# A change to a kernel

A Trainium2 kernel in Tile. Each change is traced through the code before it is run; then its result is given, and at the end why.

## The inputs

From the reference program:

~~~python
D_MODEL = 1024
BATCH = 1
SEQ = 256
DEPTH = 2
N_A_LAYERS = DEPTH // 2
N_B_LAYERS = DEPTH - N_A_LAYERS
N_SUBLAYERS = 3
GLA_HEADS = 4
GLA_DK = D_MODEL // 2 // GLA_HEADS
GLA_DV = D_MODEL // GLA_HEADS
GLA_GATE_RANK = 16
GLA_TAU = 16.0
GLA_CHUNK = 64
MLA_HEADS = 8
QK_NOPE = 128
QK_ROPE = 64
V_HEAD = 128
KV_LORA = 256
Q_LORA = 384
ROPE_THETA = 10000.0
Q_BLOCK = 128
D_FF = 2816
EPS = 1e-6
MAX_POS_OFFSET = 1024
kernel_name = 'gla_mla_yoco_hybrid'
_drawn_inputs = setup_inputs
def setup_inputs(seed: int = 0) -> dict:
    key = jax.random.key(seed)
    ks = jax.random.split(key, 24)
    D = D_MODEL
    f32 = jnp.float32
    def w(k, shape, fan_in):
        return jax.random.normal(k, shape, f32) * fan_in ** -0.5
    def gain(k, shape):
        return 1.0 + 0.1 * jax.random.normal(k, shape, f32)
    def bias(k, shape):
        return 0.01 * jax.random.normal(k, shape, f32)
    gla_in_cols = 2 * GLA_HEADS * GLA_DK + 2 * GLA_HEADS * GLA_DV + GLA_GATE_RANK
    offsets = jax.random.randint(ks[2], (BATCH, 1), 0, MAX_POS_OFFSET, dtype=jnp.int32)
    return {
        'x': jax.random.normal(ks[0], (BATCH, SEQ, D), f32),
        'c': jax.random.normal(ks[1], (BATCH, D), f32),
        'positions': offsets + jnp.arange(SEQ, dtype=jnp.int32)[None, :],
        'cond_w': w(ks[3], (DEPTH, D, 3 * N_SUBLAYERS * D), D),
        'cond_b': bias(ks[4], (DEPTH, 3 * N_SUBLAYERS * D)),
        'norm_g': gain(ks[5], (DEPTH, N_SUBLAYERS, 2, D)),
        'ffn_w_gu': w(ks[6], (DEPTH, 2, D, 2 * D_FF), D),
        'ffn_w_down': w(ks[7], (DEPTH, 2, D_FF, D), D_FF),
        'gla_w_in': w(ks[8], (N_A_LAYERS, D, gla_in_cols), D),
        'gla_w_gate_up': w(ks[9], (N_A_LAYERS, GLA_GATE_RANK, GLA_HEADS * GLA_DK), GLA_GATE_RANK),
        'gla_b_gate': 0.1 * jax.random.normal(ks[10], (N_A_LAYERS, GLA_HEADS * GLA_DK), f32),
        'gla_g_out': gain(ks[11], (N_A_LAYERS, GLA_DV)),
        'gla_w_out': w(ks[12], (N_A_LAYERS, GLA_HEADS * GLA_DV, D), GLA_HEADS * GLA_DV),
        'kv_g_in': gain(ks[13], (D,)),
        'kv_cond_w': w(ks[14], (D, 2 * D), D),
        'kv_cond_b': bias(ks[15], (2 * D,)),
        'mla_w_kv_a': w(ks[16], (D, KV_LORA + QK_ROPE), D),
        'mla_g_kv': gain(ks[17], (KV_LORA,)),
        'mla_w_kv_b': w(ks[18], (KV_LORA, MLA_HEADS * (QK_NOPE + V_HEAD)), KV_LORA),
        'mla_w_dq': w(ks[19], (N_B_LAYERS, D, Q_LORA), D),
        'mla_g_q': gain(ks[20], (N_B_LAYERS, Q_LORA)),
        'mla_w_uq': w(ks[21], (N_B_LAYERS, Q_LORA, MLA_HEADS * (QK_NOPE + QK_ROPE)), Q_LORA),
        'mla_w_out': w(ks[22], (N_B_LAYERS, MLA_HEADS * V_HEAD, D), MLA_HEADS * V_HEAD),
    }
def setup_inputs(seed=0):
    import zlib
    import numpy as np
    out = dict(_drawn_inputs(seed))
    spreads = {}
    factors = {'kv_cond_b': 8.0, 'mla_g_q': 4.422}
    for name, (base, spread) in spreads.items():
        noise = np.random.default_rng([zlib.crc32(name.encode()), seed]).standard_normal(out[name].shape)
        drawn = base * np.exp(spread * noise) if base else spread * noise
        out[name] = __import__('jax').numpy.asarray(drawn.astype(out[name].dtype))
    for name, factor in factors.items():
        out[name] = (out[name] * factor).astype(out[name].dtype)
    return out
~~~

## The kernel

This version passes the check below. Parts that the changes do not touch are left out, as marked.

~~~python
from contextlib import ExitStack
import heapq
import numpy as np
import concourse.bass as bass
import concourse.tile as tile
from concourse import mybir
from concourse._compat import with_exitstack
F32 = mybir.dt.float32
F32R = mybir.dt.float32r
BF16 = mybir.dt.bfloat16
U8 = mybir.dt.uint8
I32 = mybir.dt.int32
AF = mybir.ActivationFunctionType
ALU = mybir.AluOpType
AX = mybir.AxisListType
P = 128
D = 1024
KT = D // P
NFF = 11
EPS = 1e-6
NEG = -3.0e38
TAU = 16.0
FFN, GLA, MLA = 0, 1, 2
SUBS = [(0, 0, FFN), (0, 1, GLA), (0, 2, FFN), (1, 0, FFN), (1, 1, MLA), (1, 2, FFN)]
LAGS = [10.2799, 7.2443, 9.4799, 6.9606, 4.9599, -4.7389]
CAPS = [32, 28, 26, 31, 30, 31]
CHAIN = -2.2125
SPLIT = [-2.0349, 10.708, -3.7217, -4.1519, 3.4987, -4.2215]
LOAD = 4.1553
SPANS = [74.4236, 65.0, 142.1562, 97.1863, 50.9282, 86.2791]
COND = 18.33
KV_SHIFT = 12.14
AT_ONCE = -1000.0
OPENING = -940.0
PATIENCE = 0.405
NW, NRAW, NCRAW = 34, 4, 4
class Op:
    __slots__ = ("idx", "eng", "fn", "cost", "preds", "succ", "left", "ready", "key", "tiles", "first",
                 "start", "end", "cap", "urgent", "prev", "table", "banks")
class Order:
    LATENCY = {
        "dma": {"scalar": 2.0, "vector": 5.0, "tensor": 1.0},
        "tensor": {"tensor": 0.0, "scalar": 0.2, "vector": 0.2},
        "scalar": {"tensor": 0.27, "scalar": 0.15, "vector": 0.145},
        "vector": {"tensor": 0.256, "scalar": 0.17, "vector": 0.13, "gpsimd": 0.2},
        "gpsimd": {"vector": 0.06},
        "loads": {"vector": 3.0},
    }
    TABLE = {AF.Exp: 1, AF.Ln: 2, AF.Silu: 3, AF.Sin: 4}
    WRITES = ("out", "accum_out", "ap", "dst")
    def __init__(self, tc):
        self.tc, self.nc = tc, tc.nc
        self.ops = []
        self.h = 0
        self.pos = [0.0, 0.0]
        self.off = None
        self.at = None
        self.shift = 0.0
        self.sub = 0
        self.task = None
        self.cap = None
        self.along = self.queue = None
        self.last = {}
        self.hist = {}
        self.tags = {}
        self.tile_tag = {}
        self.tile_ops = {}
    def tile(self, pool, shape, dt, name, tag, bufs):
        t = pool.tile(list(shape), dt, name=name, tag=tag, bufs=bufs)
        self.tags[tag] = bufs
        self.tile_tag[t.tensor.name] = tag
        return t
    class Engine:
        def __init__(self, order, name):
            self.order, self.name = order, name
        def __getattr__(self, method):
            return lambda *args, **kw: self.order.note(self.name, method, args, kw)
    def engine(self, name):
        return Order.Engine(self, name)
    @staticmethod
    def region(ap):
        dims = list(ap.ap)
        step = dims[0][0]
        lo = ap.offset % step if step else ap.offset
        hi = lo + sum(s * (n - 1) for s, n in dims[1:] if s > 0) + 1
        p0 = ap.offset // step if step else 0
        if str(ap.space).endswith(bass.MemoryType.PSUM):
            lo, hi = lo // 512 * 512, -(-hi // 512) * 512
        return p0, p0 + dims[0][1], lo, hi
    def cost(self, eng, method, outs, ins, kw):
        o = outs[0]
        n = 1
        for d in o.shape[1:]:
            n *= d
        psum = any(str(i.space).endswith(bass.MemoryType.PSUM) for i in ins)
        if method == "dma_start":
            src = kw["in_"]
            return max(0.1, n * o.shape[0] * 4 / 360e3)
        if eng == "tensor":
            if method == "transpose":
                return 0.109
            if ins[0].dtype == F32R:
                return n / 2400.0 + 0.003 if n >= 256 else 0.213
            return max(n, 64) * 4 / 2400.0 + 0.005
        if eng == "scalar":
            ptr = sum(1 for k in ("scale", "bias") if isinstance(kw.get(k), bass.AP))
            return 0.833e-3 * n + (0.05 if psum else 0.092) + 0.093 * ptr + (0.09 if "accum_out" in kw else 0.0)
        if eng == "gpsimd":
            return (0.464 + 0.165 * (n - 1)) if kw.get("op") == ALU.pow else 0.05 + 1e-3 * n
        ptr = 0.06 if any(isinstance(kw.get(k), bass.AP) for k in ("scalar", "scalar1", "scalar2")) \
            and (method == "tensor_scalar" or not psum) and method != "tensor_tensor_reduce" else 0.0
        if method in ("tensor_copy", "tensor_scalar", "memset") and not psum \
                and not str(o.space).endswith(bass.MemoryType.PSUM) and n > 1:
            return 0.521e-3 * n + 0.068 + ptr
        if method == "tensor_reduce":
            n = 1
            for d in ins[0].shape[1:]:
                n *= d
        if psum and method in ("tensor_reduce", "tensor_tensor", "copy_predicated"):
            return 1.042e-3 * n + 0.068
        return 1.042e-3 * n + ptr + (0.125 if psum else 0.068) + (0.07 if method == "tensor_tensor_reduce" else 0.0)
    def note(self, eng, method, args, kw):
        nc = self.nc
        names = {"matmul": ("out", "lhsT", "rhs"), "memset": ("ap", "constant")}.get(method, ("out", "in_"))
        kw = dict(zip(names, args), **kw)
        outs = [v for k, v in kw.items() if k in self.WRITES and isinstance(v, bass.AP)]
        ins = [v for k, v in kw.items() if k not in self.WRITES and isinstance(v, bass.AP)]
        op = Op()
        op.idx = len(self.ops)
        op.eng = {"sync": "dma", "gpsimd": "loads"}[eng] if method == "dma_start" else eng
        op.fn = lambda: getattr(getattr(nc, eng), method)(**kw)
        op.table = self.TABLE.get(kw.get("func")) if eng == "scalar" else None
        op.cost = self.cost(eng, method, outs, ins, kw)
        h = self.h
        if self.at is not None:
            op.key = self.at
        else:
            op.key = self.pos[h] + LAGS[self.sub] * h + self.shift
            if eng == "tensor":
                self.pos[h] += op.cost
        if self.off is not None:
            op.key += self.off
        elif op.eng in ("dma", "loads"):
            op.key += LOAD
        elif eng != "tensor":
            op.key += CHAIN
        op.urgent = self.off is None or self.off == AT_ONCE
        op.cap = self.cap
        op.preds, op.tiles, op.first, op.prev, op.banks = {}, [], [], None, set()
        seen = set()
        for aps, write in ((ins, False), (outs, True)):
            for ap in aps:
                if str(ap.space).endswith(bass.MemoryType.DRAM):
                    continue
                name = ap.tensor.name
                r = self.region(ap)
                if eng != "tensor" and str(ap.space).endswith(bass.MemoryType.PSUM):
                    op.banks.update((name, b) for b in range(r[2], r[3], 512))
                hist = self.hist.setdefault(name, [])
                keep = []
                for e in hist:
                    (q, qr, qw) = e
                    if qr[0] < r[1] and r[0] < qr[1] and qr[2] < r[3] and r[2] < qr[3] and q is not op:
                        if write or qw:
                            op.preds[q.idx] = q
                        if write and r[0] <= qr[0] and qr[1] <= r[1] and r[2] <= qr[2] and qr[3] <= r[3]:
                            continue
                    keep.append(e)
                keep.append((op, r, write))
                self.hist[name] = keep
                if name in self.tile_tag and name not in seen:
                    seen.add(name)
                    if name not in self.tile_ops:
                        self.tile_ops[name] = 0
                        op.first.append(name)
                    self.tile_ops[name] += 1
                    op.tiles.append(name)
        if self.along is not None:
            self.tile_ops[self.along] = 0
            op.first.append(self.along)
        if method == "memset" and outs[0].tensor.name in self.tile_tag and self.ops:
            q = self.ops[-1]
            op.preds[q.idx] = q
        if self.queue is not None:
            q = self.last.get(self.queue)
            if q is not None:
                op.preds.setdefault(q.idx, q)
                op.prev = q
            self.last[self.queue] = op
        op.succ = []
        for q in op.preds.values():
            q.succ.append(op)
        op.left = len(op.preds)
        op.ready = 0.0
        self.ops.append(op)
    @staticmethod
    def latency(a, b):
        if b.eng in ("dma", "loads"):
            return 1.25
        if a.eng == "dma" and a.key < OPENING:
            return 1.0
        return Order.LATENCY[a.eng].get(b.eng, 0.2)
    def issue(self):
        engines = ("tensor", "scalar", "vector", "gpsimd", "dma", "loads")
        free = dict.fromkeys(engines, 0.0)
        pending = {e: [] for e in engines}
        avail = {e: [] for e in engines}
        slots = {t: [0.0] * n for t, n in self.tags.items()}
        wait = {t: [] for t in self.tags}
        left = dict(self.tile_ops)
        last = dict.fromkeys(left, 0.0)
        for op in self.ops:
            if op.left == 0:
                heapq.heappush(pending[op.eng], (0.0, op.key, op.idx, op))
        order = []
        table = None
        bank = {}
        while True:
            best = None
            for e in engines:
# ... lines 221 to 224 left out
                else:
                    continue
                if best is None or t < best[0]:
                    best = (t, e)
            if best is None:
                break
            t, e = best
            while pending[e] and pending[e][0][0] <= t + 1e-9:
                _, k, i, op = heapq.heappop(pending[e])
                heapq.heappush(avail[e], (k, i, op))
            if not avail[e]:
                continue
            free[e] = t
# ... lines 238 to 240 left out
            for n in op.first:
                tag = self.tile_tag[n]
                need[tag] = need.get(tag, 0) + 1
            for tag, c in need.items():
                s = slots[tag]
                c += max(0, self.tags[tag] - op.cap) if op.cap is not None and tag == "w" else 0
                if len(s) < c:
                    blocked = (tag, None)
# ... lines 249 to 252 left out
            if blocked:
                if blocked[1] is None:
                    wait[blocked[0]].append(op)
                else:
                    heapq.heappush(pending[e], (blocked[1], k, i, op))
                continue
            after = 0.0
            for b in op.banks:
                q = bank.get(b)
                if q is not None and q.eng != e:
                    after = max(after, q.end + self.latency(q, op))
            if after > t + 1e-9:
                heapq.heappush(pending[e], (after, k, i, op))
                continue
            if op.cost > 0.5 and not op.urgent:
                soon = [p for p in pending[e] if p[3].urgent and p[0] <= t + PATIENCE]
                if soon:
                    heapq.heappush(avail[e], (k, i, op))
# ... lines 271 to 273 left out
            for n in op.first:
                slots[self.tile_tag[n]].pop(0)
            if op.table is not None and op.table != table:
                table, t = op.table, t + 1.28
            op.start, op.end = t, t + op.cost
            free[e] = op.end
            for b in op.banks:
                bank[b] = op
            order.append(op)
            for n in op.tiles:
                left[n] -= 1
                tag = self.tile_tag[n]
                first = 1.25 if tag in ("raw", "craw") else 0.27
                last[n] = max(last[n], op.end + (2.0 if e == "dma" else first))
                if left[n] == 0:
                    tag = self.tile_tag[n]
                    slots[tag].append(last[n])
                    slots[tag].sort()
                    for w in wait[tag]:
                        heapq.heappush(pending[w.eng], (max(w.ready, last[n]), w.key, w.idx, w))
                    wait[tag] = []
            for q in op.succ:
                q.left -= 1
                q.ready = max(q.ready, op.end + (0.0 if q.prev is op else self.latency(op, q)))
                if q.left == 0:
                    heapq.heappush(pending[q.eng], (q.ready, q.key, q.idx, q))
        if len(order) != len(self.ops):
            stuck = {t: len(w) for t, w in wait.items() if w}
            raise RuntimeError(f"no order: {len(order)} of {len(self.ops)} issued, waiting {stuck} at {t:.1f}")
        order.sort(key=lambda o: (o.start, o.idx))
        place = {o.idx: i for i, o in enumerate(order)}
        assert all(place[i] < place[o.idx] for o in order for i in o.preds)
        self.end = max(o.end for o in order)
        prev = {}
        for op in order:
            ins = op.fn().ins
            for tag in {self.tile_tag[n] for n in op.first}:
                if tag in prev and prev[tag].engine != ins.engine:
                    self.tc.add_manual_dep(
# ... lines 313 to 316 left out
class Pair:
    def __init__(self, banks):
        self.banks = banks
    def __getitem__(self, at):
        rows, cols = at
        n = cols.start // 512
        return self.banks[n][rows, cols.start - 512 * n:cols.stop - 512 * n]
def _cody_waite():
    two_pi = 2.0 * np.pi
    parts, rest = [], two_pi
    for _ in range(3):
        m, e = np.frexp(rest)
        part = np.ldexp(np.floor(m * 256.0) / 256.0, e)
        parts.append(float(np.float32(part)))
        rest -= part
    parts.append(float(np.float32(rest)))
    return parts
@with_exitstack
def trunk_kernel(ctx: ExitStack, tc: tile.TileContext, a: dict, out: bass.AP):
    order = Order(tc)
    class nc:
        vector, scalar, tensor = order.engine("vector"), order.engine("scalar"), order.engine("tensor")
        gpsimd, sync = order.engine("gpsimd"), order.engine("sync")
    PSUM = bass.MemoryType.PSUM
    const = ctx.enter_context(tc.tile_pool(name="const", bufs=1))
    pool = ctx.enter_context(tc.tile_pool(name="pool", bufs=1))
    small = ctx.enter_context(tc.tile_pool(name="small", bufs=8))
    psum = ctx.enter_context(tc.tile_pool(name="psum", bufs=2, space=PSUM))
    def wtile(name, dt=F32, shape=(P, 1024)):
        return order.tile(pool, shape, dt, name, "w", NW)
    def raw_tile(tag="raw", bufs=NRAW):
        return order.tile(pool, [P, 1024], F32, tag, tag, bufs)
    def yt():
        return Pair([order.tile(psum, [P, 512], F32, "y", f"y{order.h}", 2) for _ in range(2)])
    def ut():
        return order.tile(psum, [P, 512], F32, "u", f"u{order.h}", 1)
    def tt():
        return order.tile(psum, [P, 512], F32, "t", f"t{order.h}", 1)
    def st(n=8, name="st"):
        return order.tile(small, [P, n], F32, name, f"s{n}", 12)
    warm = const.tile([P, 8], F32, name="warm")
    nc.vector.memset(warm, 0.0)
    nc.scalar.activation(out=warm, in_=warm, func=AF.Silu)
    order.at = -2000.0
    x_sb = [const.tile([P, D], F32, name=f"x{h}") for h in range(2)]
    cact = const.tile([P, D], F32, name="cact")
    crow = const.tile([8, P], F32, name="crow")
    nc.sync.dma_start(out=crow, in_=a["c"].rearrange("o (k p) -> (o k) p", k=8))
    nc.sync.dma_start(out=x_sb[0], in_=a["x"][0])
    NCOL = a["cols"].shape[1]
    cols = const.tile([P, NCOL], F32, name="cols")
    for o, n in ((0, 24), (144, 16)):
        nc.gpsimd.dma_start(out=cols[:, o:o + n], in_=a["cols"][:, o:o + n])
    order.at = -900.0
    for o, n in ((24, 120), (160, NCOL - 160)):
        nc.sync.dma_start(out=cols[:, o:o + n], in_=a["cols"][:, o:o + n])
    order.at = None
    for o in [72 * l + 24 * b + 8 for l in range(2) for b in range(3)] + [248]:
        nc.vector.tensor_scalar(out=cols[:, o:o + 8], in0=cols[:, o:o + 8], scalar1=1.0, scalar2=None, op0=ALU.add)
    C_CB, C_NG, C_KB, C_KG, C_GO, C_GQ, C_GKV = 0, 144, 240, 256, 264, 266, 269
    ident = const.tile([P, P], F32, name="ident")
    nc.gpsimd.memset(ident, 1.0)
    nc.gpsimd.affine_select(out=ident, in_=ident, pattern=[[-1, P]], compare_op=ALU.is_equal,
                            fill=0.0, base=0, channel_multiplier=1)
    junks = [const.tile([P, D], BF16, name=f"junk{i}") for i in range(2)]
    mhalf = const.tile([P, 8], F32, name="mhalf")
    nc.gpsimd.memset(mhalf, -0.5)
    epsilon = const.tile([P, 1], F32, name="epsilon")
    nc.vector.memset(epsilon, EPS)
    def busy(t, n):
        for i in range(n):
            nc.tensor.matmul(t[:, i % 4 * P:(i % 4 + 1) * P], ident, ident, start=True, stop=True)
    t = tt()
    busy(t, 6)
    nc.tensor.transpose(out=t[:, 0:8], in_=crow, identity=ident[0:8, 0:8])
    ccol = const.tile([P, 8], F32, name="ccol")
    nc.scalar.activation(out=ccol, in_=t[:, 0:8], func=AF.Silu)
    for b in range(2):
        t = tt() if b == 0 else ut()
        for i in range(4):
            c = 4 * b + i
            nc.tensor.transpose(out=t[:, i * P:(i + 1) * P], in_=ccol[:, c:c + 1].broadcast_to([P, P]), identity=ident)
        nc.scalar.copy(out=cact[:, b * 512:(b + 1) * 512], in_=t)
    busy(yt().banks[0], 5)
    L = {}
    def late_constants():
        tril = L["tril"] = const.tile([P, P], F32, name="tril")
        after = L["after"] = const.tile([P, P], F32, name="after")
        ind = L["ind"] = const.tile([P, 2], F32, name="ind")
        nc.gpsimd.memset(tril, 1.0)
        nc.gpsimd.affine_select(out=tril, in_=tril, pattern=[[1, P]], compare_op=ALU.is_ge,
                                fill=0.0, base=0, channel_multiplier=-1)
        nc.gpsimd.memset(tril[0:64, 64:128], 0.0)
        nc.gpsimd.memset(after, 1.0)
        nc.gpsimd.affine_select(out=after, in_=after, pattern=[[-1, P]], compare_op=ALU.is_gt,
                                fill=0.0, base=0, channel_multiplier=1)
        nc.gpsimd.memset(after[64:128, 0:64], 0.0)
        nc.gpsimd.memset(ind, 0.0)
        nc.gpsimd.memset(ind[0:64, 0:1], 1.0)
        nc.gpsimd.memset(ind[64:128, 1:2], 1.0)
        for name, m in (("tril_r", tril), ("after_r", after)):
            L[name] = const.tile([P, P], F32R, name=name)
            nc.vector.tensor_copy(out=L[name], in_=m)
        keep = L["keep"] = const.tile([P, 4, P], U8, name="keep")
        for h in range(4):
            nc.vector.tensor_copy(out=keep[:, h, :], in_=tril)
        causal = L["causal"] = const.tile([P, P], F32, name="causal")
        nc.gpsimd.memset(causal, 0.0)
        nc.gpsimd.affine_select(out=causal, in_=causal, pattern=[[-1, P]], compare_op=ALU.is_ge,
                                fill=NEG, base=0, channel_multiplier=1)
        wgate = L["wgate"] = const.tile([P, 512], F32, name="wgate")
        nc.gpsimd.memset(wgate, 0.0)
        nc.sync.dma_start(out=wgate[0:17, :], in_=a["gate_w"])
    cos_sb, sin_sb = [], []
    def rope_tables():
        invf = const.tile([P, 32], F32, name="invf")
        nc.sync.dma_start(out=invf, in_=a["inv_freq"].to_broadcast([P, 32]))
        c1, c2, c3, c4 = _cody_waite()
        magic = 12582912.0
        big = 4096.0
        for h in range(2):
            pi = st(1, "posi").bitcast(I32)
            nc.sync.dma_start(out=pi, in_=a["pos"][h])
            pf = st(1, "posf")
            nc.vector.tensor_copy(out=pf, in_=pi)
            r = const.tile([P, 32], F32, name=f"rot{h}")
            nc.vector.tensor_scalar(out=r, in0=invf, scalar1=pf, scalar2=None, op0=ALU.mult)
            k = const.tile([P, 32], F32, name=f"rotk{h}")
            for mul in (big, 1.0):
                nc.vector.tensor_scalar(out=k, in0=r, scalar1=float(1.0 / (2.0 * np.pi * mul)),
                                        scalar2=magic, op0=ALU.mult, op1=ALU.add)
                nc.vector.tensor_scalar(out=k, in0=k, scalar1=magic, scalar2=None, op0=ALU.subtract)
                for cc in (c1, c2, c3, c4):
                    nc.vector.scalar_tensor_tensor(out=r, in0=k, scalar=-cc * mul, in1=r,
                                                   op0=ALU.mult, op1=ALU.add)
            pi_f = float(np.nextafter(np.float32(np.pi), np.float32(0)))
            nc.vector.tensor_scalar(out=r, in0=r, scalar1=pi_f, scalar2=-pi_f, op0=ALU.min, op1=ALU.max)
            sn = const.tile([P, 32], F32, name=f"sin{h}")
            cs = const.tile([P, 32], F32, name=f"cos{h}")
            nc.scalar.activation(out=sn, in_=r, func=AF.Sin)
            nc.scalar.activation(out=k, in_=r, func=AF.Abs)
            nc.vector.tensor_scalar(out=k, in0=k, scalar1=-1.0, scalar2=float(np.pi / 2),
                                    op0=ALU.mult, op1=ALU.add)
            nc.scalar.activation(out=cs, in_=k, func=AF.Sin)
            cos_sb.append(cs)
            sin_sb.append(sn)
    cache = {}
    def split(src, width, name):
        hi = wtile(f"{name}h", F32R, (P, width))
        lo = wtile(f"{name}l", F32R, (P, width))
        order.off, order.cap = SPLIT[order.sub], CAPS[order.sub]
        order.along, order.queue = lo.tensor.name, "split"
        nc.scalar.copy(out=hi, in_=src)
        order.along = order.queue = None
        nc.vector.tensor_tensor(out=lo, in0=src, in1=hi, op=ALU.subtract)
        order.off = order.cap = None
        return hi, lo
    def weights(key, src, widths):
        if key not in cache:
            got = []
            for t, w in enumerate(widths):
                raw = raw_tile()
                order.queue = "load"
                nc.sync.dma_start(out=raw[:, :w], in_=src[t])
                order.queue = None
                got.append(split(raw[:, :w], w, "w"))
            cache[key] = got
        return cache.pop(key) if order.h else cache[key]
    def mm3(dst, xh, xl, wh, wl, first, last):
        nc.tensor.matmul(dst, xh, wh, start=first, stop=False)
        nc.tensor.matmul(dst, xh, wl, start=False, stop=False)
        nc.tensor.matmul(dst, xl, wh, start=False, stop=last)
    mods = {}
    ready = {}
    def cond_pair(key, src, dests, first=None):
        if key not in mods:
            mods[key] = const.tile([P, 16 if key == "kv" else 24], F32, name=f"mods_{key}")
        for t, (dc, bc) in enumerate(dests):
            v = raw_tile("craw", NCRAW)
            was = order.at
            if first is not None:
                order.at = first + t
            nc.sync.dma_start(out=v, in_=src[t])
            order.at = was
            nc.vector.tensor_tensor_reduce(out=v, in0=v, in1=cact, scale=1.0, scalar=cols[:, bc:bc + 1],
                                           op0=ALU.mult, op1=ALU.add, accum_out=mods[key][:, dc:dc + 1])
    def times_gain(key, j, n, g):
        m = mods[key][:, 8 + j:8 + j + n]
        nc.vector.tensor_tensor(out=m, in0=m, in1=cols[:, g + j:g + j + n], op=ALU.mult)
    def cond_ss(s):
        layer, sub, _ = SUBS[s]
        o = C_CB + layer * 72 + sub * 24
        g = C_NG + (layer * 3 + sub) * 16
        for j in range(8):
            yield lambda j=j: cond_pair(s, a["cond"][layer, sub * 12 + j], [(j, o + j), (8 + j, o + 8 + j)])
        def fin():
            times_gain(s, 0, 8, g)
            ready[("ss", s)] = (mods[s][:, 8:16], mods[s][:, 0:8])
        yield fin
    def cond_kv():
        for j in range(8):
            yield lambda j=j: cond_pair("kv", a["kv_cond"][j], [(j, C_KB + j), (8 + j, C_KB + 8 + j)])
        def fin():
            times_gain("kv", 0, 8, C_KG)
            ready["kv"] = (mods["kv"][:, 8:16], mods["kv"][:, 0:8])
        yield fin
# ... lines 523 to 545 left out
    def conditioning(tasks, span):
        start = order.pos[0]
        for i, task in enumerate(tasks):
            order.at, order.off = start + span * i / len(tasks), COND
            order.task = (start, i / len(tasks))
            task()
        order.task = None
        order.at = order.off = None
    def rstd(dst, ss, n=1):
        v = st(n, "var")
        nc.vector.tensor_scalar(out=v, in0=ss, scalar1=EPS, scalar2=None, op0=ALU.add)
        nc.gpsimd.tensor_tensor(out=dst, in0=v, in1=mhalf[:, :n], op=ALU.pow)
    def x_rstd(x):
        s2 = st(2, "ss2")
        for n in range(2):
            c = slice(n * 512, (n + 1) * 512)
            nc.scalar.activation(out=junks[order.h][:, c], in_=x[:, c], func=AF.Square, scale=1.0 / 32.0,
                                 accum_out=s2[:, n:n + 1])
        v = st(1, "var")
        nc.vector.tensor_scalar(out=v, in0=s2[:, 0:1], scalar1=s2[:, 1:2], scalar2=EPS, op0=ALU.add, op1=ALU.add)
        r = st(1, "rs")
        nc.gpsimd.tensor_tensor(out=r, in0=v, in1=mhalf[:, :1], op=ALU.pow)
        return r
    def post(h, y, gp, dst=None):
# ... lines 570 to 575 left out
        for n in range(2):
            c = slice(n * 512, (n + 1) * 512)
            nc.vector.scalar_tensor_tensor(out=x[:, c], in0=z[:, c], scalar=r, in1=x[:, c],
                                           op0=ALU.mult, op1=ALU.add)
            if dst is not None:
                nc.sync.dma_start(out=dst[:, c], in_=x[:, c])
    HL = 2
    XS = 2
    HI = [0, 1]
    def to_hilo(src32, hi, lo, act=False):
        if act:
            nc.scalar.copy(out=hi, in_=src32)
        else:
            nc.vector.tensor_copy(out=hi, in_=src32)
        nc.vector.tensor_tensor(out=lo, in0=src32, in1=hi, op=ALU.subtract)
    def pre(h, mod, keep=False):
# ... lines 592 to 601 left out
        for b in range(2):
# ... lines 603 to 606 left out
            for i in range(4):
                c = 4 * b + i
                if b == 0:
                    nc.scalar.activation(out=h32[:, c, :], in_=t[:, i * P:(i + 1) * P], func=AF.Identity,
                                         scale=sc[:, c:c + 1], bias=sh[:, c:c + 1])
                else:
# ... lines 613 to 622 left out
    def transposed(src, n, hi, lo, gain=None):
        for b in range((n + 3) // 4):
            cs = range(4 * b, min(4 * b + 4, n))
            t = tt()
            for i, c in enumerate(cs):
                nc.tensor.transpose(out=t[:, i * P:(i + 1) * P], in_=src[:, c * P:(c + 1) * P], identity=ident)
            if gain is None:
                w = len(cs) * P
                nc.scalar.copy(out=hi[:, 4 * b:4 * b + len(cs), :], in_=t[:, :w])
                nc.vector.tensor_tensor(out=lo[:, 4 * b:4 * b + len(cs), :], in0=t[:, :w],
                                        in1=hi[:, 4 * b:4 * b + len(cs), :], op=ALU.subtract)
            else:
                for i, c in enumerate(cs):
                    nc.scalar.activation(out=hi[:, c, :], in_=t[:, i * P:(i + 1) * P], func=AF.Copy,
                                         scale=gain(c))
                    nc.vector.scalar_tensor_tensor(out=lo[:, c, :], in0=t[:, i * P:(i + 1) * P],
                                                   scalar=gain(c), in1=hi[:, c, :],
                                                   op0=ALU.mult, op1=ALU.subtract)
    def project_out(key, name, src_hi, src_lo, y):
        for j in range(4):
            ws = weights((key, j), a[name][j], [1024, 1024])
            for t in range(2):
                k = 2 * j + t
                for n in range(2):
                    c = slice(n * 512, (n + 1) * 512)
                    mm3(y[:, c], src_hi[:, k, :], src_lo[:, k, :], ws[t][0][:, c], ws[t][1][:, c],
                        k == 0, k == KT - 1)
    NS = 4
    first = {}
    class Sides:
        def __init__(self, tiles, h):
            self.tiles, self.h = tiles, h
        def __getitem__(self, at):
            k = at[1]
            return self.tiles[k // 4][:, k % 4, self.h, :]
    def start():
        o = C_CB
        both = (P, 4, 2, P)
        xT = [wtile("xT", F32, both) for _ in range(2)]
        def normed(h):
            order.h = h
            xs = wtile("xs")
            v, r = st(1, "var"), st(1, "rs")
            order.at = (-600.0, -580.0)[h]
            nc.vector.tensor_tensor_reduce(out=xs, in0=x_sb[h], in1=x_sb[h], scale=1.0 / D, scalar=epsilon,
                                           op0=ALU.mult, op1=ALU.add, accum_out=v)
            nc.gpsimd.tensor_tensor(out=r, in0=v, in1=mhalf[:, :1], op=ALU.pow)
            for b in range(2):
                c = slice(b * 512, (b + 1) * 512)
                if h == 0:
                    nc.scalar.activation(out=xs[:, c], in_=x_sb[h][:, c], func=AF.Copy, scale=r)
                else:
                    nc.vector.tensor_scalar(out=xs[:, c], in0=x_sb[h][:, c], scalar1=r, scalar2=None, op0=ALU.mult)
            order.at = None
            for b in range(2):
                t = tt() if b == 0 else ut()
                for i in range(4):
                    c = 4 * b + i
                    nc.tensor.transpose(out=t[:, i * P:(i + 1) * P], in_=xs[:, c * P:(c + 1) * P], identity=ident)
                order.at = (-595.0, -575.0)[h]
                nc.scalar.copy(out=xT[b][:, :, h, :], in_=t.rearrange("p (i k) -> p i k", i=4))
                order.at = None
            order.h = 0
        hi = [wtile("hhi", F32R, both) for _ in range(2)]
        lo = [wtile("hlo", F32R, both) for _ in range(2)]
        h32 = [wtile("h32", F32, both) for _ in range(2)]
        hh = [(Sides(hi, h), Sides(lo, h)) for h in range(2)]
        us = []
        m = None
        for k in range(KT):
            if k == 0:
                normed(0)
                order.at = -590.0
            cond_pair(0, a["cond"][0, k], [(k, o + k), (8 + k, o + 8 + k)], -1000.0 + 10 * k)
            times_gain(0, k, 1, C_NG)
            order.at = None
            w = []
            for p in range(2):
                raw = raw_tile()
                order.queue = "load"
                order.at = -1000.0 + 10 * k + 4 + p
                nc.sync.dma_start(out=raw, in_=a["w_start"][k, p])
                order.queue = None
                order.at = (-574.0, -560.0)[p] if k == 0 else None
                w.append(split(raw, 1024, "w"))
                order.at = None
            if k == 0:
                order.at = -995.5
                nc.sync.dma_start(out=x_sb[1], in_=a["x"][1])
                order.at = None
                normed(1)
                for h in range(2):
                    order.h = h
                    y = yt()
                    us.append([ut(), tt(), y.banks[0], y.banks[1]])
                order.h = 0
                order.pos[1] = order.pos[0]
                m = mods[0]
            b, e = k // 4, k % 4
            for h in range(2):
# ... lines 723 to 725 left out
                for dst in (hi, h32):
                    nc.scalar.activation(out=dst[b][:, e, h], in_=xT[b][:, e, h], func=AF.Identity,
                                         scale=m[:, 8 + k:9 + k], bias=m[:, k:k + 1])
                nc.vector.tensor_tensor(out=lo[b][:, e, h], in0=h32[b][:, e, h], in1=hi[b][:, e, h],
# ... lines 730 to 744 left out
    def gated(u, sg=None):
        if sg is None:
            sg = order.tile(pool, [P, 256], F32, "sg", "sg", 3)
        nc.scalar.activation(out=sg, in_=u[:, 0:256], func=AF.Silu)
        nc.vector.tensor_tensor(out=sg, in0=u[:, 256:512], in1=sg, op=ALU.mult)
        return sg
    def ffn(h, s, hh):
        layer, sub, _ = SUBS[s]
        f = 0 if sub == 0 else 1
        hi, lo = hh
        y = yt()
        def down(j, sg):
            ghi = order.tile(pool, [P, 2, P], F32R, "ghi", "ghi", 2)
            glo = order.tile(pool, [P, 2, P], F32R, "glo", "glo", 2)
            transposed(sg, 2, ghi, glo)
            ws = weights(("dn", s, j), a["w_dn"][(layer * 2 + f) * NFF + j], [1024, 1024])
            for n in range(2):
                for t in range(2):
                    c = slice(n * 512, (n + 1) * 512)
                    mm3(y[:, c], ghi[:, t, :], glo[:, t, :], ws[t][0][:, c], ws[t][1][:, c],
                        j == 0 and t == 0, j == NFF - 1 and t == 1)
        due = []
        for j in range(NFF):
            if (h, j) in first:
                due.append((j, first.pop((h, j))))
            else:
                u = ut()
                for q in range(2):
                    ws = weights(("gu", s, j, q), a["w_gu"][((layer * 2 + f) * NFF + j) * 2 + q], [1024, 1024])
                    for t in range(2):
                        wh = ws[t][0].rearrange("p (k n) -> p k n", k=2)
                        wl = ws[t][1].rearrange("p (k n) -> p k n", k=2)
                        for e in range(2):
                            k = q * 4 + t * 2 + e
                            mm3(u, hi[:, k, :], lo[:, k, :], wh[:, e, :], wl[:, e, :], k == 0, k == KT - 1)
                due.append((j, gated(u)))
            while len(due) > 1 or due and j == NFF - 1:
                down(*due.pop(0))
        return y
    states = {}
    def gla(h, s, hh):
        hi, lo = hh
        def column(idx, widths_k, n):
            u = ut()
            k = 0
            for pi, piece in enumerate(a["gla_in"][idx]):
                ws = weights(("gin", idx, pi), piece, [kk * n for kk in widths_k[pi]])
                for (wh, wl), kk in zip(ws, widths_k[pi]):
                    wh = wh.rearrange("p (k n) -> p k n", k=kk)
                    wl = wl.rearrange("p (k n) -> p k n", k=kk)
                    for e in range(kk):
                        mm3(u[:, :n], hi[:, k, :], lo[:, k, :], wh[:, e, :], wl[:, e, :], k == 0, k == KT - 1)
                        k += 1
            return u
# ... lines 799 to 801 left out
        gl = order.tile(small, [P, P], F32, "gl", "gl", 2)
        nc.gpsimd.memset(gl[:, 16:P], 0.0)
        nc.gpsimd.memset(gl[:, 16:17], 1.0)
        nc.vector.tensor_copy(out=gl[:, 0:16], in_=u[:, 0:16])
        nc.scalar.copy(out=v[:, 0:256], in_=u[:, 16:272])
# ... lines 807 to 810 left out
        glT = order.tile(small, [P, P], F32, "glT", "glT", 2)
        nc.vector.tensor_copy(out=glT, in_=t[:, 0:P])
        z = tt()
        nc.tensor.matmul(z, glT, L["wgate"], start=True, stop=True)
# ... lines 815 to 817 left out
        la, az = la2[:, 0:512], la2[:, 512:1024]
        nc.scalar.activation(out=az, in_=z, func=AF.Abs)
        nc.vector.tensor_scalar(out=la, in0=z, scalar1=0.0, scalar2=1.0 / TAU, op0=ALU.min, op1=ALU.mult)
        nc.scalar.activation(out=az, in_=az, func=AF.Exp, scale=-1.0)
# ... lines 822 to 829 left out
        def summed(dst, mask):
            nc.tensor.matmul(dst, mask, lah, start=True, stop=False)
            nc.tensor.matmul(dst, mask, lal, start=False, stop=True)
# ... lines 833 to 843 left out
            nc.tensor.matmul(dec_ps[:, 2 * hd:2 * hd + 2], la[:, hd * P:(hd + 1) * P], L["ind"], start=True, stop=True)
# ... lines 845 to 929 left out
    def rope(dst, src, cs, sn, nh):
        cb = cs.rearrange("p (o d) -> p o d", o=1).broadcast_to([P, nh, 32])
        sb = sn.rearrange("p (o d) -> p o d", o=1).broadcast_to([P, nh, 32])
        t = wtile("rt", F32, (P, 2, nh, 32))
        x1, x2 = src[:, :, 0:32], src[:, :, 32:64]
        nc.vector.tensor_tensor(out=dst[:, :, 0:32], in0=x1, in1=cb, op=ALU.mult)
        nc.vector.tensor_tensor(out=t[:, 0], in0=x2, in1=sb, op=ALU.mult)
        nc.vector.tensor_tensor(out=dst[:, :, 32:64], in0=x1, in1=sb, op=ALU.mult)
        nc.vector.tensor_tensor(out=t[:, 1], in0=x2, in1=cb, op=ALU.mult)
        nc.vector.tensor_tensor(out=dst[:, :, 0:32], in0=dst[:, :, 0:32], in1=t[:, 0], op=ALU.subtract)
        nc.vector.tensor_tensor(out=dst[:, :, 32:64], in0=dst[:, :, 32:64], in1=t[:, 1], op=ALU.add)
    def mla_kv(h, xn):
# ... lines 942 to 953 left out
        kvs["krT", h] = const.tile([P, 2, P], F32, name=f"krT{h}")
# ... lines 955 to 1001 left out
    def mla(h, s, hh):
# ... lines 1003 to 1015 left out
        nc.scalar.copy(out=cq, in_=u[:, 0:384])
        nc.scalar.activation(out=junks[order.h][:, 0:384], in_=cq, func=AF.Square, accum_out=s1)
        v1 = st(1, "msq")
        nc.vector.tensor_scalar(out=v1, in0=s1, scalar1=1.0 / 384.0, scalar2=EPS, op0=ALU.mult, op1=ALU.add)
        r = st(1, "rsq")
        nc.gpsimd.tensor_tensor(out=r, in0=v1, in1=mhalf[:, :1], op=ALU.pow)
        nc.vector.tensor_scalar(out=cq, in0=cq, scalar1=r, scalar2=None, op0=ALU.mult)
        qhi = wtile("qhi", F32R, (P, 3, P))
        qlo = wtile("qlo", F32R, (P, 3, P))
        transposed(cq, 3, qhi, qlo, gain=lambda c: cols[:, C_GQ + c:C_GQ + c + 1])
        qn_ps = yt()
        for k in range(3):
            ws = weights(("uqn", k), [a["uq_n"][k]], [1024])
# ... lines 1029 to 1059 left out
        for g in range(2):
            pr = wtile("pr", F32, (P, 4, nk))
            for gg in range(nb):
# ... lines 1063 to 1079 left out
                for i in range(per):
                    nc.scalar.activation(out=pr[:, gg * per + i, :], in_=sv[:, i, :], func=AF.Exp, scale=scale,
                                         bias=mx[:, i:i + 1], accum_out=sm[:, i:i + 1])
                nc.vector.reciprocal(out=sm[:, :per], in_=sm[:, :per])
# ... lines 1084 to 1095 left out
                for kb in range(nb):
                    nc.tensor.matmul(o[:, i * P:(i + 1) * P], kvs["v", kb][:, hd * P:(hd + 1) * P], pT[:, kb, i, :],
                                     start=(kb == 0), stop=(kb == nb - 1))
            nc.scalar.copy(out=ohi[:, 4 * g:4 * g + 4, :], in_=o)
            nc.vector.tensor_tensor(out=olo[:, 4 * g:4 * g + 4, :], in0=o, in1=ohi[:, 4 * g:4 * g + 4, :],
                                    op=ALU.subtract)
        y = yt()
        project_out("mout", "mla_out", ohi, olo, y)
        return y
    def half(h):
        order.h = h
        for s, (layer, sub, kind) in enumerate(SUBS):
            order.sub = s
            if h == 0:
                tasks = list(cond_gate(s))
                if s + 1 < len(SUBS):
                    tasks += cond_ss(s + 1)
                if s == 3:
                    tasks += cond_kv()
                conditioning(tasks, SPANS[s])
                if s == 0:
                    late_constants()
                if s == 2:
                    rope_tables()
            if s == 0:
                hh = begin[h]
            else:
                hh, xn = pre(h, ready[("ss", s)], s == 3)
                if s == 3:
                    kv_x = xn
            if kind == MLA:
                order.shift = KV_SHIFT
                mla_kv(h, kv_x)
                order.shift = 0.0
            y = {FFN: ffn, GLA: gla, MLA: mla}[kind](h, s, hh)
            post(h, y, ready[("gp", s)], out[h] if s == len(SUBS) - 1 else None)
    begin = start()
    half(0)
    half(1)
    order.issue()
def _pieces(w, kts, col0, n):
    k = w.shape[0] // P
    v = w[:, col0:col0 + n].reshape(k, P, n).transpose(1, 0, 2)
    res, o = [], 0
    for kk in kts:
        res.append(np.ascontiguousarray(v[:, o:o + kk]).reshape(P, kk * n))
        o += kk
    return res
def _halves(v):
    return np.ascontiguousarray(np.swapaxes(v.reshape(*v.shape[:-1], 2, 1024), -2, -3))
def _layout(i):
    L = {}
# ... lines 1148 to 1159 left out
    def col(v):
        return np.asarray(v).reshape(-1, P).T
    L["cols"] = np.ascontiguousarray(np.concatenate(
        [col(i["cond_b"]), col(i["norm_g"]), col(i["kv_cond_b"]), col(i["kv_g_in"]), col(i["gla_g_out"]),
         col(i["mla_g_q"]), col(i["mla_g_kv"])], axis=1))
# ... lines 1165 to 1191 left out
def kernel(**inputs):
    import concourse.bacc as bacc
    from concourse.bass_utils import run_bass_kernel_spmd
    L = _layout({k: np.asarray(v) for k, v in inputs.items()})
    nc = bacc.Bacc("TRN2", target_bir_lowering=False, num_devices=1)
    arrays, a = {}, {}
    for name, v in L.items():
        arrays[f"in_{name}"] = v
        a[name] = nc.dram_tensor(f"in_{name}", v.shape, mybir.dt.from_np(v.dtype), kind="ExternalInput").ap()
    out = nc.dram_tensor("out", (2, P, D), F32, kind="ExternalOutput").ap()
# ... lines 1202 to 1211 left out
~~~

## The check

Each version is built for the chip and then run in the instruction-level simulator with its race detector on. The run must end, and the outputs must be finite and agree with the reference within bounds. A version can fail by a data race, a semaphore race, a deadlock, NaN or inf, wrong values, a read of memory that it has not written, or a refusal by the build. The simulator fills memory that was never written with NaN and refuses most reads of bytes that still belong to an earlier tile. Tile gives a tile its slot at its first write; tiles of one tag take their slots in the order in which the code first writes them, while other ready work may be reordered; a deadlock over slots is found when the kernel is built.

## Change 1, to the kernel above

~~~diff
--- before.py
+++ after.py
@@ -31,6 +31,7 @@
 COND = 18.33
 KV_SHIFT = 12.14
 AT_ONCE = -1000.0
+BUSY = [2, 1, 5, 9]
 OPENING = -940.0
 PATIENCE = 0.405
 NW, NRAW, NCRAW = 34, 4, 4
@@ -59,7 +60,7 @@
         self.sub = 0
         self.task = None
         self.cap = None
-        self.along = self.queue = None
+        self.along = self.queue = self.after = self.after_eng = None
         self.last = {}
         self.hist = {}
         self.tags = {}
@@ -127,9 +128,9 @@
         ins = [v for k, v in kw.items() if k not in self.WRITES and isinstance(v, bass.AP)]
         op = Op()
         op.idx = len(self.ops)
-        op.eng = {"sync": "dma", "gpsimd": "loads"}[eng] if method == "dma_start" else eng
+        op.eng = {"sync": "dma", "scalar": "loads"}[eng] if method == "dma_start" else eng
         op.fn = lambda: getattr(getattr(nc, eng), method)(**kw)
-        op.table = self.TABLE.get(kw.get("func")) if eng == "scalar" else None
+        op.table = None if op.eng == "loads" else self.TABLE.get(kw.get("func")) if eng == "scalar" else None
         op.cost = self.cost(eng, method, outs, ins, kw)
         h = self.h
         if self.at is not None:
@@ -181,6 +182,8 @@
         if method == "memset" and outs[0].tensor.name in self.tile_tag and self.ops:
             q = self.ops[-1]
             op.preds[q.idx] = q
+        if self.after is not None and eng == self.after_eng:
+            op.preds.setdefault(self.after.idx, self.after)
         if self.queue is not None:
             q = self.last.get(self.queue)
             if q is not None:
@@ -366,7 +369,7 @@
     NCOL = a["cols"].shape[1]
     cols = const.tile([P, NCOL], F32, name="cols")
     for o, n in ((0, 24), (144, 16)):
-        nc.gpsimd.dma_start(out=cols[:, o:o + n], in_=a["cols"][:, o:o + n])
+        nc.scalar.dma_start(out=cols[:, o:o + n], in_=a["cols"][:, o:o + n])
     order.at = -900.0
     for o, n in ((24, 120), (160, NCOL - 160)):
         nc.sync.dma_start(out=cols[:, o:o + n], in_=a["cols"][:, o:o + n])
@@ -387,17 +390,18 @@
         for i in range(n):
             nc.tensor.matmul(t[:, i % 4 * P:(i % 4 + 1) * P], ident, ident, start=True, stop=True)
     t = tt()
-    busy(t, 6)
+    busy(t, BUSY[0])
     nc.tensor.transpose(out=t[:, 0:8], in_=crow, identity=ident[0:8, 0:8])
     ccol = const.tile([P, 8], F32, name="ccol")
     nc.scalar.activation(out=ccol, in_=t[:, 0:8], func=AF.Silu)
+    busy(yt().banks[0], BUSY[1])
     for b in range(2):
         t = tt() if b == 0 else ut()
         for i in range(4):
             c = 4 * b + i
             nc.tensor.transpose(out=t[:, i * P:(i + 1) * P], in_=ccol[:, c:c + 1].broadcast_to([P, P]), identity=ident)
         nc.scalar.copy(out=cact[:, b * 512:(b + 1) * 512], in_=t)
-    busy(yt().banks[0], 5)
+    busy(yt().banks[0], BUSY[2])
     L = {}
     def late_constants():
         tril = L["tril"] = const.tile([P, P], F32, name="tril")
@@ -655,6 +659,7 @@
         def __getitem__(self, at):
             k = at[1]
             return self.tiles[k // 4][:, k % 4, self.h, :]
+    powers = []
     def start():
         o = C_CB
         both = (P, 4, 2, P)
@@ -667,6 +672,7 @@
             nc.vector.tensor_tensor_reduce(out=xs, in0=x_sb[h], in1=x_sb[h], scale=1.0 / D, scalar=epsilon,
                                            op0=ALU.mult, op1=ALU.add, accum_out=v)
             nc.gpsimd.tensor_tensor(out=r, in0=v, in1=mhalf[:, :1], op=ALU.pow)
+            powers.append(order.ops[-1])
             for b in range(2):
                 c = slice(b * 512, (b + 1) * 512)
                 if h == 0:
@@ -692,6 +698,7 @@
         for k in range(KT):
             if k == 0:
                 normed(0)
+                busy(yt().banks[0], BUSY[3])
                 order.at = -590.0
             cond_pair(0, a["cond"][0, k], [(k, o + k), (8 + k, o + 8 + k)], -1000.0 + 10 * k)
             times_gain(0, k, 1, C_NG)
@@ -1114,7 +1121,9 @@
                     tasks += cond_kv()
                 conditioning(tasks, SPANS[s])
                 if s == 0:
-                    late_constants()
+                    order.after, order.after_eng = powers[1], "vector"
+                late_constants()
+                order.after = None
                 if s == 2:
                     rope_tables()
             if s == 0:
~~~

### Trace

**Step 1. The hunks in order.**
- `BUSY = [2, 1, 5, 9]`: counts for the warm-up matmuls.
- `self.after = self.after_eng = None`: new Order state.
- `note`: `scalar` DMAs map to "loads", the `gpsimd` mapping goes, and `table` is None for loads.
- `note`: an extra predecessor when `self.after` is set and the engine matches.
- `cols` loads (columns 0:24 and 144:160) move from the gpsimd queue to the scalar queue.
- `busy`: 2 instead of 6 on the first `tt()`, a new 1 on a `yt()`, then 5.
- `powers = []`, and `powers.append(order.ops[-1])` after each pow in `normed`.
- `busy(yt().banks[0], BUSY[3])` after `normed(0)`: tag y0.
- `half`: the `late_constants()` call leaves the `if s == 0:` body. It touches const tiles tril, after, ind, tril_r, after_r, keep, causal, wgate.

**Step 2. The scalar DMA.** It is a plain fp32 copy from DRAM to SBUF, and the Trainium skill's DMA page lists ACT as an HWDGE issuer. `op.eng` becomes "loads", and `op.fn` still calls `nc.scalar.dma_start`. No printed `gpsimd.dma_start` remains to hit a missing key. The cost branch for `dma_start` comes before the scalar branch. The two writes are ranges 0:24 and 144:160; the sync writes are 24:144 and 160:NCOL, so they are disjoint. The later `tensor_scalar` on `cols` gets its predecessors from `hist`. Closed.

**Step 3. Warm-up matmuls.** BUSY[0]=2 writes columns 0:256 of t, then the transpose writes 0:8 of the same bank; both are TensorE writes, and each has `start=True` or is a transpose. The activation reads columns 0:8 only, which the transpose wrote. BUSY[3]=9 uses `i % 4`, so i=8 returns to columns 0:128: in bounds. `ident` is written earlier by gpsimd.

**Step 4. Could the extra `yt()` exhaust y0?** Each call makes two tiles under tag y0 with bufs=2, but only `banks[0]` is written. A slot is taken at first write, so the unwritten tile takes none. The busy tiles have no reader, and their last matmul releases them. At the new call three single y0 tiles exist in sequence, and the later `y.banks[0]`, `y.banks[1]` can take both slots. Closed by `left[n] == 0` returning the slot.

**Step 5. `powers` and `after`.** `start()` runs `normed(0)` and `normed(1)` before `half(0)`, so `powers[1]` exists. `order.ops[-1]` is the gpsimd pow just noted. `preds.setdefault` runs before `q.succ.append(op)` and `op.left = len(op.preds)`, so the count is consistent. The pow has a lower index and does not depend on the constants. Among Order's own predecessors: no cycle from this edge.

**Step 6. The moved call.** The code now reads `if s == 0: order.after, ... = ...` and then, at the outer indentation, `late_constants()`. It lies inside `if h == 0:`, so it runs for s=0,1,2,3,4,5: six times instead of once. Call 1 makes set #1, call 6 makes set #6. `L` is overwritten each time.

**Step 7. Does it grow SBUF?** `const` has bufs=1 and the tiles pass only `name=`. Tiles of one tag share the slot. The six `tril` tiles then compete for one 512-byte slot, likewise `after`, `tril_r`, `after_r`, `keep` and `causal`; the 8-byte `ind` and the 2048-byte `wgate` have one slot each too. The question is thus lifetime, not space.

**Step 8. Who reads which set?** `half(0)` traces everything before `half(1)`.
- gla in half 0 (s=1) follows call 2: it reads set #2.
- mla in half 0 (s=4) follows call 5: any mask it takes from `L` is set #5.
- gla and mla in half 1 read set #6.

All sets hold the same values, so the values themselves are not at risk. The danger is when set n+1 is first written.

**Step 9. Does Order know of the shared slot?** `note` records slots only for names in `tile_tag`, which `order.tile` fills; `const.tile` does not. `hist` is keyed by `ap.tensor.name`. The passing code uses repeated names such as "y" and "u" and counts each in `tile_ops` as a separate tile, so tensor names are distinct per tile. `hist` therefore has no entry linking `tril_r` #3 to `tril_r` #2. No predecessor holds set #3 behind the gla readers of set #2.

**Step 10. When does `issue` emit them?** The memsets of sets #2 to #6 have no predecessor: the extra memset rule asks for `tile_tag`. They are ready at time 0.0. `gpsimd` carries only short pows besides, so once key order lets it, it emits all six sets in its idle time. The vector copies into `tril_r`, `after_r` and `keep` follow when `vector` has nothing of smaller key ready. These have a large key, but a gap in the vector work is enough. The half-0 `summed` matmuls come after the whole first FFN, about 74 by `SPANS[0]`.

**Step 11. Follow one slot.** Emitted order is: `tril_r` #2 written, `tril_r` #3 written, ..., #6 written, then `nc.tensor.matmul(dst, mask, lah, ...)` of half 0 reading #2. The write of #3 must wait for the release of #2, whose last accessor is the `lal` matmul behind that one, placed later. That matmul needs `la`, which needs vector work emitted after the copy into #3. If the vector stream keeps the copy at its place, vector waits for tensor and tensor waits for vector.

**Step 12. Could reordering save it?** Suppose that other ready work may pass the blocked copy. Then half 1's gla must wait until half 0 has read #2 for the last time and #3, #4, #5 have passed through the slot. Half 1 lags by only 7.2443, while Order emitted its first writes under tag "w" as if #6 were available early. Those first writes keep code order, so a half-1 tile blocked on #6 holds back later half-0 "w" tiles. The same holds for `causal` if mla reads it: half 1 needs #6, and half 0 must finish with #5, at a lag of 4.9599. The deciding middle lines of gla and mla are left out, so this second cycle is possible rather than shown.

**Step 13. Would it be a race or stale read instead?** A new tile gets the slot only after the old one's accessors, so bytes are not overwritten under a reader. The error form is waiting. `assert all(place[i] < place[o.idx] ...)` checks only known predecessors and does not see the slot.

**Step 14. Weighing.** The DMA move and warm-up counts close, and the `after` edge makes no cycle among Order's own predecessors. The six-fold `late_constants()` puts six generations on single slots that Order does not track, and emits later generations ahead of the readers of earlier ones. The forecast is a slot deadlock found at build. The remaining doubt is whether reordering of ready work carries all generations through, in which case the values would be right.

Verdict before the run: it deadlocks (chance of passing: 27 in 100).

### Result

The version deadlocked.

~~~text
DeadlockException: Deadlock detected!
Tile tril_450 (needed by I-2156, InstMemset from kernel.py::132) is waiting for a slot of tag 'tril' (without tag= or offset=, a tile's tag is its name) of pool 'const' (bufs=1); all of that tag's slots are held by tril_211.
Tile after_451 (needed by I-2160, InstMemset from kernel.py::132) is waiting for a slot of tag 'after' (without tag= or offset=, a tile's tag is its name) of pool 'const' (bufs=1); all of that tag's slots are held by after_212.
Tile wgate_457 (needed by I-2178, InstMemset from kernel.py::132) is waiting for a slot of tag 'wgate' (without tag= or offset=, a tile's tag is its name) of pool 'const' (bufs=1); all of that tag's slots are held by wgate_218.
Tile ind_644 (needed by I-2198, InstMemset from kernel.py::132) is waiting for a slot of tag 'ind' (without tag= or offset=, a tile's tag is its name) of pool 'const' (bufs=1); all of that tag's slots are held by ind_452.
Tile causal_1451 (needed by I-2301, InstMemset from kernel.py::132) is waiting for a slot of tag 'causal' (without tag= or offset=, a tile's tag is its name) of pool 'const' (bufs=1); all of that tag's slots are held by causal_1287.
Tile craw_133 (needed by I-2324, InstDMACopy from kernel.py::132) is waiting for a slot of tag 'craw' (without tag= or offset=, a tile's tag is its name) of pool 'pool' (bufs=4); all of that tag's slots are held by craw_104, craw_105, craw_125, craw_126.
If the tiles on a line above must be live at the same time, raise bufs= for their tag or give some of them another tag.
  line 1215, in kernel: with tile.TileContext(nc) as tc:
~~~

## Trying a fix

Steps 6 and 9 to 11 found it: the outdented `late_constants()` runs six times. Set two's `tril_450`, `after_451`, `wgate_457` wait on `tril_211`, `after_212`, `wgate_218`; `ind_644` waits on `ind_452`, `causal_1451` on `causal_1287`. `craw_133` is likely fallout. The call belongs under `if s == 0:`.

~~~diff
--- before.py
+++ after.py
@@ -1123,6 +1123,6 @@
                 if s == 0:
                     order.after, order.after_eng = powers[1], "vector"
-                late_constants()
-                order.after = None
+                    late_constants()
+                    order.after = None
                 if s == 2:
                     rope_tables()
~~~

With one call, each constant tag in `const` has one generation for its one slot, so none of the five constant waits can arise. The edge to `powers[1]`, the scalar loads and the `BUSY` counts stay. What remains is a changed emission order: the `craw` wait could return if it had its own cause, or the extra y0 tile could upset the PSUM slots. The passing version already used single-bank y0 tiles, so both look small. Chance of passing: 90 in 100.

The patched version passed the check.

The run confirms that indenting the call back under `if s == 0:` cures the fault for the check; the patched version was not run on a chip. The change keeps its scalar loads, `BUSY` counts and `powers[1]` edge, and loses only the repeated calls, which would have made the same values again. The patched version is the passing kernel with those hunks added, so its pass covers them together; no run tested them one by one. The forecast's "the extra y0 tile" miscounts: the change adds two, at `BUSY[1]` and `BUSY[3]`. The printed code shows no other place to mend.

## Why change 1 failed

An untagged tile takes its name as tag, so in `const`, with `bufs=1`, each name has one slot and a later set waits for the release of the earlier one. `issue` counts slots only for tiles made through `order.tile`, so nothing in its order provides for that wait. The message names the tiles that hold the slots but not the accesses that keep them held, so the full circle of waits is not shown. Before the change the `if s == 0:` around the call protected these lines: one set was made.

On a chip. The build stops while the instructions are being ordered, so no program exists and nothing reaches a chip.

The trace in hindsight. The forecast was right, and by the real cause. Steps 6, 7 and 9 decided it, and they hold.

Step 10 is false: "The memsets of sets #2 to #6 have no predecessor". Only the first memset of each tile has none. `nc.gpsimd.memset(tril[0:64, 64:128], 0.0)` depends on the `affine_select` before it, and `nc.gpsimd.memset(ind[0:64, 0:1], 1.0)` on the whole-tile memset. Its clause "`gpsimd` carries only short pows besides" is false too: `gla` also issues `nc.gpsimd.memset(gl[:, 16:P], 0.0)` there.

Step 11, which the try credits too, followed a guessed `tril_r` pair, which the message does not name. Step 12's half-1 cycle rested on left-out gla and mla lines and remains not shown. The first result settles the doubt in step 14: reordering did not carry the sets through. The patched version passed with the scalar loads, the warm-up counts and the `after` edge in place, which agrees with the steps that closed them.

To carry over. When an edit makes a call that allocates tiles run more often, count the tiles it now makes under each tag, which is the name where no tag is given, against the `bufs` of that tag. If there are more tiles than slots, check that the order of the instructions lets the earlier tiles be released before the later first writes, and that a kernel with its own ordering code tracks those slots.
